# A change to a kernel

A Trainium2 kernel in raw Bass. Each change is traced through the code before it is run; then its result is given, and at the end why.

## The inputs

From the reference program:

~~~python
D_MODEL = 1024
BATCH = 1
SEQ = 512
DEPTH = 2
GRID_W = 64
CTX_LEN = 256
N_MIXERS = 2
HEAD_DIM = 64
N_Q_HEADS = D_MODEL // HEAD_DIM
N_KV_HEADS = N_Q_HEADS // 4
GQA_GROUP = N_Q_HEADS // N_KV_HEADS
Q_DIM = N_Q_HEADS * HEAD_DIM
KV_DIM = N_KV_HEADS * HEAD_DIM
WINDOW = 128
ATTN_BLOCK = 128
ROPE_THETA = 10000.0
ROPE_AXIS_DIM = HEAD_DIM // 2
CONV_WIDTH = 3
D_FF_DENSE = 2816
N_EXPERTS = 8
TOP_K = 2
D_FF_EXPERT = 3584
MOE_BLOCK = 128
LN_EPS = 1e-5
MASK_VALUE = -1e30
DEEPNORM_ALPHA = (2 * DEPTH) ** 0.25
DEEPNORM_BETA = (8 * DEPTH) ** -0.25
N_ATTN_LAYERS = (DEPTH + N_MIXERS - 1) // N_MIXERS
N_CONV_LAYERS = DEPTH // N_MIXERS
N_DENSE_LAYERS = (DEPTH + 1) // 2
N_MOE_LAYERS = DEPTH // 2
kernel_name = 'hybrid_window_gqa_shortconv_moe_dit'
_drawn_inputs = setup_inputs
def setup_inputs(seed: int = 0) -> dict:
    key = jax.random.key(seed)
    ks = jax.random.split(key, 22)
    D = D_MODEL
    def nrm(k, shape, scale):
        return jax.random.normal(k, shape, jnp.float32) * scale
    return {
        'x': nrm(ks[0], (BATCH, SEQ, D), 1.0),
        'c': nrm(ks[1], (BATCH, D), 1.0),
        'ctx': nrm(ks[2], (BATCH, CTX_LEN, D), 1.0),
        'c_ctx': nrm(ks[3], (D,), 1.0),
        'w_mod': nrm(ks[4], (DEPTH, D, 6 * D), 0.5 * D ** -0.5),
        'b_mod': nrm(ks[5], (DEPTH, 6 * D), 0.01),
        'ln_g': 1.0 + nrm(ks[6], (DEPTH, 2, D), 0.02),
        'ln_b': nrm(ks[7], (DEPTH, 2, D), 0.02),
        'attn_w_qkv': nrm(ks[8], (N_ATTN_LAYERS, D, Q_DIM + 2 * KV_DIM), D ** -0.5),
        'attn_w_o': nrm(ks[9], (N_ATTN_LAYERS, Q_DIM, D), Q_DIM ** -0.5 * DEEPNORM_BETA),
        'attn_sink': nrm(ks[10], (N_ATTN_LAYERS, N_Q_HEADS), 0.5),
        'conv_w_in': nrm(ks[11], (N_CONV_LAYERS, D, 3 * D), D ** -0.5),
        'conv_w': nrm(ks[12], (N_CONV_LAYERS, CONV_WIDTH, D), CONV_WIDTH ** -0.5),
        'conv_w_out': nrm(ks[13], (N_CONV_LAYERS, D, D), D ** -0.5 * DEEPNORM_BETA),
        'ffn_w1': nrm(ks[14], (N_DENSE_LAYERS, D, D_FF_DENSE), D ** -0.5),
        'ffn_w3': nrm(ks[15], (N_DENSE_LAYERS, D, D_FF_DENSE), D ** -0.5),
        'ffn_w2': nrm(ks[16], (N_DENSE_LAYERS, D_FF_DENSE, D), D_FF_DENSE ** -0.5 * DEEPNORM_BETA),
        'moe_router': nrm(ks[17], (N_MOE_LAYERS, D, N_EXPERTS), D ** -0.5),
        'moe_w1': nrm(ks[18], (N_MOE_LAYERS, N_EXPERTS, D, D_FF_EXPERT), D ** -0.5),
        'moe_w3': nrm(ks[19], (N_MOE_LAYERS, N_EXPERTS, D, D_FF_EXPERT), D ** -0.5),
        'moe_w2': nrm(ks[20], (N_MOE_LAYERS, N_EXPERTS, D_FF_EXPERT, D), D_FF_EXPERT ** -0.5 * DEEPNORM_BETA),
    }
def setup_inputs(seed=0):
    import zlib
    import numpy as np
    out = dict(_drawn_inputs(seed))
    spreads = {}
    factors = {'ctx': 6.689, 'c_ctx': 3.238, 'b_mod': 6.411, 'attn_sink': 64.0}
    for name, (base, spread) in spreads.items():
        noise = np.random.default_rng([zlib.crc32(name.encode()), seed]).standard_normal(out[name].shape)
        drawn = base * np.exp(spread * noise) if base else spread * noise
        out[name] = __import__('jax').numpy.asarray(drawn.astype(out[name].dtype))
    for name, factor in factors.items():
        out[name] = (out[name] * factor).astype(out[name].dtype)
    return out
~~~

## The kernel

This version passes the check below. Parts that the changes do not touch are left out, as marked.

~~~python
from contextlib import ExitStack, contextmanager
import concourse.bass as bass
from concourse import mybir
F32 = mybir.dt.float32
F32R = mybir.dt.float32r
I32 = mybir.dt.int32
U32 = mybir.dt.uint32
ALU = mybir.AluOpType
ACT = mybir.ActivationFunctionType
AX = mybir.AxisListType
P = 128
D = 1024
KD = D // P
T = 512
CTX = 256
HD = 64
NH = 16
NKV = 4
FF = 2816
NE = 8
FE = 3584
UNIT = 2048
BLK = 128
NBLK = T // BLK
WIN = 3 * BLK
NKEY = CTX + WIN
FF_PARTS = (8, 6, 8)
GROUPS = FE // 512
# ... lines 29 to 34 stand in the diff
MASKED = -1e30
DOWN6 = ([0, 1], [2, 3, 4], [5, 6, 7])
NPAIR = NBLK * NH // 2
# ... lines 38 to 44 left out
MOD_A = 8
MOD_E = 12
MOD_B = 4
# ... lines 48 to 57 left out
N_RC = 272
class Turns:
    def __init__(self):
        self.at, self.levels = {}, []
    def n(self, key):
        v = self.at.get(key, 0) + 1
        self.at[key] = v
        for i, per in self.levels:
            if per.get(key):
                v = i * per[key] + v
        return v
    def skip(self, key, k):
        self.at[key] = self.at.get(key, 0) + k
# ... lines 71 to 74 left out
    def loop(self, eng, count, per, start=0):
        before = dict(self.at)
        with eng.Fori(start, start + count) if isinstance(count, int) else eng.Fori(0, count) as i:
            self.levels.append((i - start if start else i, per))
            yield i
            self.levels.pop()
        for key in set(per) | set(self.at):
            did = self.at.get(key, 0) - before.get(key, 0)
            assert did == per.get(key, 0), (key, did, per.get(key, 0))
            if isinstance(count, int):
                self.at[key] = before.get(key, 0) + count * did
def program(nc, small, xT_in, ctxT_in, rope, maskin, rconst, lnrow, w_mod, w_pre, w_moe, out):
    with ExitStack() as ctx:
        def sem(name):
            return ctx.enter_context(nc.semaphore(name))
        base = 16512
        limit = 229344
        cur = [base]
        def put(name, shape, dt, at=None):
            size = 4
            for s in shape[1:]:
                size *= s
            off = cur[0] if at is None else at
            t = nc.alloc_sbuf_tensor_at(name, shape, dt, offset=off)
            if at is None:
                cur[0] += size
                assert cur[0] <= limit, (name, cur[0])
            else:
                assert at + size <= limit, (name, at + size)
            return t
        RAW = [put(f"raw{i}", [P, UNIT], F32) for i in range(4)]
        o_hi = cur[0]
        HI = [put(f"hi{i}", [P, UNIT], F32R) for i in range(3)]
        o_lo = cur[0]
        LO = [put(f"lo{i}", [P, UNIT], F32R) for i in range(3)]
        o_xz = cur[0]
        XZ = put("xz", [P, KD, T], F32)
        o_ah = cur[0]
        AH = put("ah", [P, KD, T], F32R)
        o_al = cur[0]
        AL = put("al", [P, KD, T], F32R)
        SMALL = put("small", [P, N_SM], F32)
        MOD = put("mod", [P, 2, 2 * 48], F32)
# ... lines 118 to 123 stand in the diff
        LSUM = put("lsum", [P, NH], F32)
        ES = put("es", [P, NH], F32)
        RS = put("rs", [P, NH], F32)
        NSINK = put("nsink", [P, NH], F32)
        CWG = put("cwg", [P, 3, 2], F32)
        cur[0] = (cur[0] + 63) // 64 * 64
        r2 = cur[0]
        Q = put("q", [P, KD, T], F32, r2)
        CX = put("cx", [P, KD, CTX], F32, r2)
        K = put("k", [P, 2, T], F32, r2 + 16384)
# ... lines 134 to 164 left out
        assert r2 + 47104 + 28672 <= limit and r2 + 45152 <= o
        HF = put("hf", [P, KD, T], F32, o_ah)
        HT = put("ht", [P, 4, D], F32, o_al)
        XTH = put("xth", [P, KD, CAP], F32R, o_xz)
        XTL = put("xtl", [P, KD, CAP], F32R, o_xz + 8192)
        XR = put("xr", [P, 4, D], F32, r2)
        RAW += [put(f"raw{i}", [P, UNIT], F32, r2 + 16384 + 8192 * (i - 4)) for i in (4, 5)]
        XG = put("xg", [P, 2, D], F32, r2 + 32768)
        HH = put("hh", [P, 2, CAP], F32R, r2 + 40960)
# ... lines 174 to 179 stand in the diff
        LOB = put("lob", [P, 2, KD, 256], F32R, o_al)
        HI5 = put("hi5", [P, UNIT], F32R, r2 + 49152)
        LO5 = put("lo5", [P, UNIT], F32R, r2 + 57344)
        RT = put("rt", [P, N_RC], F32, r2 + 45088)
        ZT = put("zt", [P, D], F32, r2 + 46176)
# ... lines 185 to 189 left out
        MSB = put("msb", [P, 2 * MOD_B, 256], F32, r2 + 50272)
        o = r2 + 65536
        LG = put("lg", [P, 4, NE], F32, o + 1088)
        MX = put("mx", [P, 4, 8], F32, o + 1216)
        IX = put("ix", [P, 4, 8], U32, o + 1344)
        IXF = put("ixf", [P, 4, 2], F32, o + 1472)
        OH = put("oh", [P, 2, 4, NE], F32, o + 1504)
        MM = put("mm", [P, 4, NE], F32, o + 1760)
        DD = put("dd", [P, 4, 4], F32, o + 1888)
# ... lines 199 to 213 stand in the diff
        YG = [[put(f"yg{i}{c}", [P, D], F32, base + 16384 + 8192 * i + 4096 * c) for c in range(2)] for i in range(2)]
        ZF = [put(f"zf{i}", [P, D], F32, base + 32768 + 4096 * i) for i in range(4)]
        BST = put("bst", [P, 2, 6], F32, base + 49152)
# ... lines 217 to 223 stand in the diff
        raw_used = [sem(f"raw_used{i}") for i in range(6)]
        hi_ready = [sem(f"hi_ready{i}") for i in range(6)]
        unit_done = [sem(f"unit_done{i}") for i in range(3)]
        pair_free = [sem(f"pair_free{i}") for i in range(3)]
        modw_in, pool_step, mod_sums = sem("w_mod_in"), sem("pool_step"), sem("mod_sums")
        mod_full, mrow_ready = sem("mod_full"), sem("mrow_ready")
        mod_free = sem("mod_free")
        silp_zero, sel_ready, alpha_done, cg_ready = map(sem, ("silp_zero", "sel_ready", "alpha_done", "cg_ready"))
        dve_step = sem("dve_step")
        silc_ready, idr_ready = sem("silc_ready"), sem("idr_ready")
        xz_ready, hf_ready = sem("xz_ready"), sem("hf_ready")
        tmp_ready, ah_ready, al_ready = map(sem, ("tmp_ready", "ah_ready", "al_ready"))
        ctx_tmp, cxh_ready, cxl_ready = map(sem, ("ctx_tmp", "cxh_ready", "cxl_ready"))
        kv_ready, rope_done = sem("kv_ready"), sem("rope_done")
        mid_done, s_full, nm_ready, pr_ready = sem("mid_scores_done"), sem("scores_full"), sem("max_ready"), sem("probs_ready")
        pt_full, pta_ready, ptd_ready, av_done = map(sem, ("pt_full", "pta_ready", "ptd_ready", "av_done"))
        sa_ready, es_ready, rs_ready, rb_full = map(sem, ("sink_arg_ready", "sink_exp_ready", "rsum_ready", "rsum_rows_full"))
        rrow_ready, nt_ready, oh_ready, ol_ready = map(sem, ("rsum_rows_ready", "attn_out_ready", "oh_ready", "ol_ready"))
        z_ready, sq_ready, stats_in, stats_full, m2_ready, var_ready, sd_ready = map(sem, (
            "z_ready", "sq_ready", "stats_in", "stats_full", "m2_ready", "var_ready", "sd_ready"))
        sg_ready, f_ready, fh_ready, fl_ready = map(sem, ("silu_ready", "f_ready", "fh_ready", "fl_ready"))
        cs_ready, yc_ready = sem("cs_ready"), sem("yc_ready")
        lg_full, mask_ready, pos_full, gate_in, gate_exp = map(sem, (
            "logits_full", "choice_ready", "pos_full", "gate_in", "gate_exp"))
        tr_full, tr_free = sem("rows_full"), sem("rows_free")
        dest_ready, routed = sem("dest_ready"), sem("routed")
        zero_ready, zeroed, scattered = sem("zero_ready"), sem("zeroed"), sem("scattered")
# ... lines 251 to 256 stand in the diff
        dg_ready, g2_full, g2_ready = sem("dg_ready"), sem("g2_full"), sem("g2_ready")
        yg_in = [sem(f"yg_in{i}") for i in range(2)]
        yg_free = sem("yg_free")
        z_part, n_ready, zg_ready, out_last = map(sem, ("z_part", "n_ready", "zg_ready", "out_last"))
        v_ready, sdf_ready, out_ready, out_done = map(sem, ("v_ready", "sdf_ready", "out_ready", "out_done"))
# ... lines 262 to 264 left out
        ident = sm("ident")
# ... lines 266 to 274 left out
        def raw8(s):
            return RAW[s][:].rearrange("p (k n) -> p k n", k=KD)
# ... lines 277 to 279 left out
        def ring_per(units):
            per = {}
            for r in SLOT[units]:
# ... lines 283 to 294 stand in the diff
        def times(per, n):
            return {k: v * n for k, v in per.items()}
        def window(b):
# ... lines 298 to 400 left out
        def attention_pe(pe):
# ... lines 402 to 404 left out
            def scores(s):
# ... lines 406 to 408 left out
                first, last = win[0] * BLK, (win[-1] + 1) * BLK
                def part(f, c, n, keys):
                    rows_ = slice(HD * f, HD * f + HD)
# ... lines 412 to 439 left out
            def row_sums(t):
                pe.wait_ge(rs_ready, t + 1)
                for q in range(2):
                    for f in range(2):
                        h = batch_cols(t).start + 2 * q + f
                        ins = pe.matmul(PSF[HD * f:HD * f + HD, ROWS_AT + q * BLK:ROWS_AT + (q + 1) * BLK],
                                        RS[:, h:h + 1].to_broadcast([P, HD]), ident, start=True, stop=True,
                                        skip_group_check=True, tile_position=(0, HD * f))
                return ins
            def turn(p, g):
# ... lines 450 to 455 left out
            def values(p, chunks):
                b, kp, n = p // 8, p % 8 // 4, n_keys(p)
                for c in chunks:
                    for f in range(2):
# ... lines 460 to 462 left out
                        ins = pe.matmul(PS[HD * f:HD * f + HD, 7, (p % 2) * BLK:(p % 2 + 1) * BLK], v,
                                        PTS[p % 2][:, n * f + c, :], start=(c == 0), stop=(c == n - 1),
                                        skip_group_check=True, tile_position=(0, HD * f))
# ... lines 466 to 500 left out
        def _(sp):
            t = Turns()
            sp.dma_start(SMALL[:], small).then_inc(small_in, 16)
            def load(slot, src):
                sp.wait_ge(raw_used[slot], t.n(("raw", slot)))
                sp.dma_start(RAW[slot][:], src).then_inc(raw_loaded[slot], 16)
# ... lines 507 to 515 left out
            sp.dma_start(COS[:], rope[:, 0:T]).then_inc(rope_in, 16)
            sp.dma_start(SIN[:], rope[:, T:2 * T]).then_inc(rope_in, 16)
# ... lines 518 to 523 left out
            for name, count, units in SEGMENTS[2:]:
                per = {k: v for k, v in ring_per(units).items() if k[0] == "raw"}
                if count > 1:
                    with t.loop(sp, count, per) as i:
                        for j, r in enumerate(SLOT[units]):
                            load(r, w_pre[bass.ds(i * units + (u0 + j), 1), :, :].rearrange("o p n -> (o p) n"))
                else:
                    for j, r in enumerate(SLOT[units]):
                        load(r, w_pre[u0 + j])
                u0 += count * units
# ... lines 534 to 564 stand in the diff
            for i in range(4):
                sp.wait_ge(out_ready, i + 1) if i < 3 else sp.wait_ge(out_last, 1)
                sp.dma_start(outv[i], ZF[i][:]).then_inc(out_done, 16)
            sp.wait_ge(out_done, 64)
        @block.gpsimd
        def _(pool):
            pool.wait_ge(ol_ready, 4 * NBLK)
            pool.dma_start(RT[:], rconst).then_inc(rc_in, 16)
            pool.wait_ge(zero_ready, 1)
            with pool.Fori(0, N_ROWS // P) as a:
                pool.dma_start(xg_d[bass.ds(a * P, P), :], ZT[:]).then_inc(zeroed, 16)
            with pool.Fori(NE * CAP // P, N_ROWS // P) as a:
                pool.dma_start(yg_d[bass.ds(a * P, P), :], ZT[:]).then_inc(zeroed, 16)
            pool.wait_ge(zeroed, 16 * (N_ROWS + MAX_OVER * CAP) // P)
# ... lines 579 to 587 left out
            for u in range(n_units):
                n, slot = u // MOD_B, u % (2 * MOD_B)
# ... lines 590 to 594 left out
                pool.tensor_tensor(MT[:], w[:, 0:4], w[:, 4:8], ALU.add).then_inc(pool_step, 1)
# ... lines 596 to 598 left out
                pool.tensor_tensor(MT[:, 0:2], MT[:, 0:2], MT[:, 2:4], ALU.add).then_inc(pool_step, 1)
                pool.wait_ge(pool_step, u * 4 + 3)
                pool.tensor_tensor(MSB[:, slot:slot + 1, :], MT[:, 0:1, :], MT[:, 1:2, :], ALU.add).then_inc(pool_step, 1)
                pool.wait_ge(pool_step, u * 4 + 4)
                pool.sem_inc(mod_sums, 1)
            pool.sem_inc(raw_used[3], 1)
            pool.wait_ge(dest_ready, 1)
            pool.wait_ge(tr_free, 4)
            for c in range(2):
                for i in range(4):
                    pool.indirect_dma_start(xg_d[:, :], bass.IndirectOffsetOnAxis(ap=DI[:, c, i:i + 1], axis=0),
                                            HT[:, i, :], None).then_inc(scattered, 16)
            pool.wait_ge(scattered, 16 * 8)
# ... lines 612 to 623 stand in the diff
            with pool.Fori(0, NE - 1) as e:
# ... lines 625 to 644 stand in the diff
                pool.wait_ge(n_ready, i + 1)
                pool.tensor_tensor(ZF[i][:], ZF[i][:], LNR[:, 0, :], ALU.mult).then_inc(zg_ready, 1)
                pool.wait_ge(zg_ready, i + 1)
                pool.tensor_tensor(ZF[i][:], ZF[i][:], LNR[:, 1, :], ALU.add).then_inc(out_ready, 1)
        @block.scalar
        def _(act):
            t = Turns()
            def full_split(r, h):
                act.wait_ge(raw_loaded[r], t.n(("raw", r)) * 16)
                act.wait_ge(unit_done[h], t.n(("hs", h)))
                act.activation(HI[h][:], RAW[r][:], ACT.Copy).then_inc(hi_ready[h], 1)
            def done(h):
                act.wait_ge(unit_done[h], t.n(("ud", h)) + 1)
            for s in raw_used:
                act.sem_inc(s, 1)
            for s in unit_done:
                act.sem_inc(s, 1)
            for s in pair_free:
# ... lines 663 to 668 stand in the diff
            act.wait_ge(silp_zero, 1)
            act.activation(SILP[:, :, 0:2], sm("cc").rearrange("p (k v) -> p k v", v=2), ACT.Silu).then_inc(silc_ready, 1)
            act.activation(IDR[:], ident, ACT.Copy).then_inc(idr_ready, 1)
            def mod_row(p):
                act.wait_ge(raw_used[2 * (p % 2) + 1], 2 + p // 2)
                act.activation(MP[p][:], PS[:, p, :], ACT.Copy).then_inc(mrow_ready, 1)
# ... lines 675 to 680 left out
            def mod_part(e):
                act.wait_ge(raw_used[3], 4 + e)
                act.wait_ge(mod_full, 1)
                act.activation(MP[e][:], PS[:, 6, :], ACT.Copy).then_inc(mrow_ready, 1)
            cnt = {"tmp": 0}
# ... lines 686 to 720 left out
            for name, count, units in SEGMENTS:
# ... lines 722 to 759 left out
                for j, h in enumerate(svs):
# ... lines 761 to 767 left out
                    if name == "kv" and j == 1:
# ... lines 769 to 774 left out
                        act.sem_inc(pair_free[2], 1)
# ... lines 776 to 784 left out
                if name == "co":
                    layer_norm(3)
                    for k in range(KD):
                        act.wait_ge(tmp_ready, cnt["tmp"] + k + 1)
                        act.activation(HF[:, k, :], XZ[:, k, :], ACT.Identity, bias=COEF[:, 3, 1, k:k + 1],
                                       scale=COEF[:, 3, 0, k:k + 1]).then_inc(hf_ready, 1)
                        act.wait_ge(hf_ready, k + 1)
                        scale_x(3, k)
# ... lines 793 to 799 stand in the diff
            high(1)
            act.wait_ge(gate_in, 1)
            act.activation(DD[:, 1, :], DD[:, 0, :], ACT.Exp).then_inc(gate_exp, 1)
            for i in range(8):
                act.wait_ge(tr_full, i + 1)
                dst = HT[:, i, :] if i < 4 else XR[:, i - 4, :]
                act.activation(dst.rearrange("p (b n) -> p b n", b=2), PS[:, 2 + 2 * (i % 2):4 + 2 * (i % 2), :],
                               ACT.Copy).then_inc(tr_free, 1)
            act.wait_ge(tr_free, 8)
            act.sem_inc(pair_free[1], 1)
            act.sem_inc(pair_free[2], 1)
            act.wait_ge(routed, 1)
            act.wait_ge(unit_done[2], t.n(("hs", 2)))
            act.preload_act_table(ACT.Silu)
            def silu(q):
                act.wait_ge(up_done[q], t.n(("up", q)))
# ... lines 816 to 821 stand in the diff
                act.wait_ge(xt_full, t.n("xt"))
                act.activation(XTH[:, 2 * q:2 * q + 2, :].rearrange("p k n -> p (k n)"), PS[:, q, :],
                               ACT.Copy).then_inc(xth_ready, 1)
            def result(r):
                act.wait_ge(y_full, r)
                act.wait_ge(ys_free, r)
                act.activation(YS[:, 0, :].rearrange("p (b n) -> p b n", b=2), PS[:, 4:6, :], ACT.Copy).then_inc(ys_a, 1)
# ... lines 829 to 852 left out
            turn = dict(RAW_TURN)
            turn.update({("up", 0): 1, ("up", 1): 1, "ht": 2})
            turn_e = times(turn, GROUPS)
            turn_e["xt"] = 4
# ... lines 857 to 860 left out
            with t.loop(act, NE - 1, turn_e) as e:
                with t.loop(act, GROUPS - 1, turn):
                    group()
                group(e + 1)
# ... lines 865 to 870 stand in the diff
                    for j in range(5):
                        high(j)
                    for i in range(4):
                        token_tiles(i)
                    with t.loop(act, GROUPS - 1, turn):
# ... lines 876 to 878 left out
            act.activation(G2R[:].rearrange("p (b n) -> p b n", b=2), PS[:, 0:2, :], ACT.Copy).then_inc(g2_ready, 1)
            for i in range(4):
                act.wait_ge(yg_in[i % 2], 32 * (i // 2 + 1))
                act.activation(ZF[i][:], YG[i % 2][0][:], ACT.Copy, scale=GA[:, 0, i:i + 1]).then_inc(z_part, 1)
# ... lines 883 to 885 left out
        def _(dve):
            t = Turns()
            def step(ins):
                ins.then_inc(dve_step, 1)
                dve.wait_ge(dve_step, t.n("step"))
# ... lines 891 to 896 left out
            def mod_batch(n):
                first = MOD_A + MOD_E + n * MOD_B
# ... lines 899 to 1011 left out
            for name, count, units in SEGMENTS:
# ... lines 1013 to 1026 left out
                elif name == "q":
                    per = dict(ringp)
                    per.update({"step": 6, "rope": 4, ("rel", id(pair_free[0])): 1, ("rel", id(pair_free[1])): 1})
                    with t.loop(dve, count, per) as i:
                        for j, h in enumerate(svs):
# ... lines 1032 to 1035 left out
                            for c in range(2):
                                dst = Q[:, bass.ds(i * 4 + (2 * j + c), 1), :].rearrange("p o n -> p (o n)")
# ... lines 1038 to 1099 left out
                else:
# ... lines 1101 to 1109 left out
                    tiles = DOWN6 if name == "dn1" else [[2 * j, 2 * j + 1] for j in range(4)]
# ... lines 1111 to 1113 left out
                    for j, h in enumerate(svs):
# ... lines 1115 to 1118 left out
                        for k in tiles[j]:
                            bank = k % 4
                            ins = residual(k, PS[:, bank, :], gate)
                            if lastpart:
# ... lines 1123 to 1125 left out
                                if k % 2:
                                    dve.sem_inc(pair_free[bank // 2], 1)
                                sums(k)
                            else:
                                step(ins)
                                if k % 2:
                                    dve.sem_inc(pair_free[bank // 2], 1)
                    if lastpart:
                        stage = {"o": 1, "dn2": 2, "co": 3}[name]
                        norm_start(stage)
                        dve.sem_inc(mod_free, 1)
# ... lines 1137 to 1140 left out
                        else:
                            for k in range(KD):
                                dve.tensor_tensor(XZ[:, k, :], XZ[:, k, :], RSTD[:], ALU.mult).then_inc(tmp_ready, 1)
# ... lines 1144 to 1150 stand in the diff
            dve.tensor_copy(LG[:, 0:2, :], PS[:, 0:2, 0:NE])
            step(dve.tensor_copy(LG[:, 2:4, :], PS[:, 6:8, 0:NE]))
            dve.sem_inc(pair_free[0], 1)
# ... lines 1154 to 1162 left out
            dve.tensor_tensor(MM[:], OH[:, 0], OH[:, 1], ALU.add).then_inc(mask_ready, 1)
            dve.tensor_tensor(DD[:, 0, :], MX[:, :, 1], MX[:, :, 0], ALU.subtract).then_inc(gate_in, 1)
            dve.wait_ge(gate_exp, 1)
            step(dve.tensor_scalar(DD[:, 2, :], DD[:, 1, :], 1.0, None, ALU.add))
            step(dve.reciprocal(GA[:, 0, :], DD[:, 2, :]))
            step(dve.tensor_tensor(GA[:, 1, :], DD[:, 1, :], GA[:, 0, :], ALU.mult))
            dve.wait_ge(pos_full, 1)
            step(dve.tensor_copy(RF[:, 0:8], PS[:, 0, 32:40]))
# ... lines 1171 to 1176 stand in the diff
                dve.tensor_tensor(PB[:, i, :], PS[:, 0, 8 * i:8 * i + 8], RT[:, 264:272], ALU.add)
                ins = dve.tensor_tensor(PT1[:, i, :], PT1[:, i, :], ADJ[:], ALU.mult)
            step(ins)
            dve.sem_inc(pair_free[0], 1)
            step(dve.tensor_tensor(PB[:], PB[:], PT1[:], ALU.add))
            for c in range(2):
                step(dve.tensor_tensor(PT1[:], OH[:, c], PB[:], ALU.mult))
                step(dve.tensor_reduce(DF[:, c, :], PT1[:], AX.X, ALU.add))
            dve.tensor_copy(DI[:], DF[:]).then_inc(dest_ready, 1)
            step(dve.tensor_copy(RF[:, 11:12], OV[:, 1, 7:8]))
# ... lines 1187 to 1193 stand in the diff
                dve.wait_ge(se_ready, t.n("se"))
                dve.tensor_tensor(HE[:], SE[:], up_view(q, 1), ALU.mult).then_inc(he_ready, 1)
            def hidden(q):
                dve.wait_ge(hh_ready, t.n("hh"))
                dve.tensor_tensor(HL[:].rearrange("p a n -> p (a n)"), PS[:, 2 * q, :],
                                  HH[:].rearrange("p a n -> p (a n)").bitcast(F32), ALU.subtract).then_inc(hl_ready, 1)
# ... lines 1200 to 1205 stand in the diff
            def result(r):
                dve.wait_ge(y_full, r)
                dve.wait_ge(ys_free, r)
                dve.tensor_copy(YS[:, 1, :].rearrange("p (b n) -> p b n", b=2), PS[:, 6:8, :]).then_inc(ys_b, 1)
# ... lines 1210 to 1234 left out
            turn = {("hs", h): 1 for _, h in WHERE.values()}
# ... lines 1236 to 1251 left out
            n_over = dve.value_load(RI[0:1, 11:12], min_val=0, max_val=MAX_OVER)
# ... lines 1253 to 1298 left out
        def _(pe):
# ... lines 1300 to 1326 left out
            def mod_unit(r, outs):
                pe.wait_ge(raw_loaded[r], t.n(("raw", r)) * 16)
                for k in range(KD):
                    j = 32 * (k % 4)
                    ins = pe.matmul(outs[j:j + 32, :], SILP[:, k, :], raw8(r)[:, k, :], start=(k < 4), stop=(k >= 4),
                                    skip_group_check=True, tile_position=(0, j))
# ... lines 1333 to 1354 left out
            def mod_cols(e):
# ... lines 1356 to 1358 left out
                for c in range(4):
                    at = 4 * e + c
                    ins = pe.matmul(PS[:, 7, at:at + 1], MP[e][:, c * P:(c + 1) * P], SEL[:, 0:1], start=True, stop=True,
                                    skip_group_check=True)
# ... lines 1363 to 1378 left out
            for name, count, units in SEGMENTS:
# ... lines 1380 to 1384 left out
                if name == "kv":
                    for r, h, j in pos:
# ... lines 1387 to 1400 left out
                        else:
                            pair(2)
                            for m in range(6):
                                bank, col = 3 + m // 2, (m % 2) * 256
# ... lines 1405 to 1480 left out
            def rows(i):
# ... lines 1482 to 1485 left out
                src = HF if i < 4 else XZ
# ... lines 1487 to 1499 left out
            for j in range(4):
                ins = pe.matmul(PS[:, 0, 32:40], ones, MM[:, j, :], start=(j == 0), stop=(j == 3),
                                skip_group_check=True)
# ... lines 1503 to 1507 left out
            def arrived(j):
                r, _ = WHERE[j]
                pe.wait_ge(raw_used[r], t.n(("raw", r)) + 1)
            def token_tiles(i):
                q = XT_ORDER[i]
                for k in (2 * q, 2 * q + 1):
                    for s in range(2):
# ... lines 1515 to 1524 stand in the diff
                    for i, k in enumerate(ks):
                        if r is not None and s == 0 and i % 2 == 0:
                            pe.wait_ge(xtl_ready, r * 4 - (3 - i // 2))
# ... lines 1528 to 1545 stand in the diff
                        for b in range(2):
                            ins = three(PS[:, 4 + 2 * s + b, :], HH[:, k, cols_], HL[:, k, cols_],
                                        hi[:, k, b * 512:(b + 1) * 512], lo[:, k, b * 512:(b + 1) * 512],
                                        first and k == 0, True)
# ... lines 1550 to 1598 stand in the diff
                                skip_group_check=True)
            ins.then_inc(g2_full, 1)
def kernel(**inputs):
# ... lines 1602 to 1619 left out
    up = np.stack([w1, w3], axis=2).reshape(FF // P, P, UNIT)
# ... lines 1621 to 1631 left out
    for name, count, units in SEGMENTS:
# ... lines 1633 to 1644 left out
    def put(name, v):
        lo, hi = SM[name]
        small[:, lo:hi] = v.reshape(P, hi - lo)
# ... lines 1648 to 1687 left out
~~~

## The check

Each version is built for the chip and then run in the instruction-level simulator with its race detector on. The run must end, and the outputs must be finite and agree with the reference within bounds. A version can fail by a data race, a semaphore race, a deadlock, NaN or inf, wrong values, a read of memory that it has not written, or a refusal by the build. The simulator fills memory that was never written with NaN and refuses most reads of bytes that still belong to an earlier tile. The race detector takes semaphore waits and drains, with what follows from them, as order. Queue order serves between TensorE's matmuls and transposes, except in the row-tile case below; on another engine it does not order a compute instruction's write after an earlier compute instruction's read, whatever the distance. It also counts as data races, when nothing orders them, two engines on one PSUM bank and 32-partition quadrant, reads included; two matmuls from different row tiles of one tiling mode into one bank and quadrant; and two Pool instructions in which different Q7 cores both read or both write the same 16 partitions, the cores being counted from each operand's start partition. A wait on an engine's compute instruction covers its earlier compute instructions. Most reads of SBUF or PSUM bytes last written under another tensor's name are refused, padding included.

## Change 1, to the kernel above

~~~diff
--- before.py
+++ after.py
@@ -29,6 +29,9 @@
 CAP = 256
 MAX_OVER = 2 * T // (CAP + 1)
 N_ROWS = (NE + MAX_OVER) * CAP
+PIECE = 32
+PIECES = 2
+N_YROWS = N_ROWS + NE * PIECES * PIECE
 ALPHA = 4 ** 0.25
 EPS = 1e-5
 SCALE = HD ** -0.5
@@ -118,6 +121,7 @@
         COEF = put("coef", [P, 4, 4, KD], F32)
         CG = put("cg", [P, KD], F32)
         SILC = put("silc", [P, KD, 2], F32)
+        o_idr = cur[0]
         IDR = put("idr", [P, P], F32R)
         NRM = put("nrm", [P, NH], F32)
         NM = put("nm", [P, NH], F32)
@@ -174,6 +178,8 @@
         HL = put("hl", [P, 2, CAP], F32R, r2 + 43008)
         SE = put("se", [P, 2, CAP], F32, r2 + 45056)
         HE = put("he", [P, 2, CAP], F32, r2 + 47104)
+        RAWP = [put("rawp0", [P, 2, KD, 256], F32, base), put("rawp1", [P, 2, KD, 256], F32, r2 + 16384)]
+        HTF = put("htf", [P, 2, PIECES * PIECE], F32, o_idr)
         HIA = put("hia", [P, 2, KD, 256], F32R, o_hi)
         LOA = put("loa", [P, 2, KD, 256], F32R, o_lo)
         HIB = put("hib", [P, 2, KD, 256], F32R, o_ah)
@@ -199,15 +205,19 @@
         PB = put("pb", [P, 4, NE], F32, o + 1952)
         PT1 = put("pt1", [P, 4, NE], F32, o + 2080)
         DF = put("df", [P, 2, 4], F32, o + 2208)
-        RF = put("rf", [P, 16], F32, o + 2240)
-        OV = put("ov", [P, 3, NE], F32, o + 2304)
-        ADJ = put("adj", [P, NE], F32, o + 2400)
+        OV = put("ov", [P, 3, NE], F32, o + 2240)
+        ADJ = put("adj", [P, NE], F32, o + 2336)
+        RF = put("rf", [P, 28], F32, o + 2368)
+        BEYOND = put("beyond", [P, 4, NE], F32, o)
+        SHIFT = put("shift", [P, 2, NE], F32, o + 128)
+        XTF = put("xtf", [P, KD, PIECES * PIECE], F32, o)
         YS = put("ys", [P, 2, D], F32, r2 + 68608)
-        o = r2 + 68000 // 32 * 32
+        o = r2 + 68096
         DI = put("di", [P, 2, 4], U32, o)
         GA = put("ga", [P, 2, 4], F32, o + 32)
-        RI = put("ri", [P, 16], I32, o + 64)
-        assert o + 128 <= limit
+        RI = put("ri", [P, 28], I32, o + 64)
+        DIY = put("diy", [P, 2, 4], U32, o + 192)
+        assert o + 224 <= r2 + 68608
         LNR = put("lnr", [P, 2, D], F32, base)
         G2R = put("g2r", [P, D], F32, base + 8192)
         DG = put("dg", [P, KD, P], F32, base + 12288)
@@ -217,7 +227,7 @@
         BAG = put("bag", [P, 4], F32, base + 49280)
         PS = ctx.enter_context(nc.psum_tensor("ps", [P, 8, 512], F32))
         xg_d = nc.dram_tensor("dispatched_x", [N_ROWS, D], F32).ap()
-        yg_d = nc.dram_tensor("expert_y", [N_ROWS, D], F32).ap()
+        yg_d = nc.dram_tensor("expert_y", [N_YROWS, D], F32).ap()
         small_in, xin, cxin, rope_in, mask_in, rc_in, lnr_in = map(sem, (
             "small_in", "x_in", "ctx_in", "rope_in", "mask_in", "routing_const_in", "lnrow_in"))
         raw_loaded = [sem(f"raw_loaded{i}") for i in range(6)]
@@ -251,6 +261,9 @@
         ht_full = sem("ht_full")
         xg_in, xt_full, xth_ready, xtl_ready = map(sem, ("xg_in", "xt_full", "xth_ready", "xtl_ready"))
         se_ready, he_ready, hh_ready, hl_ready = map(sem, ("se_ready", "he_ready", "hh_ready", "hl_ready"))
+        load_turn = sem("load_turn")
+        up_raw_free = [sem("up_first_raw_free"), sem("up_second_raw_free")]
+        down_raw_free = [sem("down_first_raw_free"), sem("down_second_raw_free")]
         up_done = [sem("up_first_done"), sem("up_second_done")]
         y_full, ys_a, ys_b, ys_free, y_out = map(sem, ("y_full", "ys_a", "ys_b", "ys_free", "y_out"))
         y_done, pool_turn = sem("expert_y_done"), sem("pool_turn")
@@ -283,12 +296,15 @@
                 for key in ("raw", "hs", "ud"):
                     per[(key, r)] = per.get((key, r), 0) + 1
             return per
-        WHERE = {0: (0, 0), 1: (1, 1), 5: (2, 5), 2: (3, 3), 3: (4, 4), 4: (5, 2)}
+        WHERE = {0: (0, 0), 1: (1, 1), 5: (2, 5), 4: (3, 2), 2: (4, 3), 3: (5, 4)}
+        RAW_OF = {0: RAWP[0][:, 0], 1: RAWP[0][:, 1], 2: RAWP[1][:, 0], 3: RAWP[1][:, 1], 4: raw8(3), 5: raw8(2)}
+        FREED = {0: up_raw_free[0], 2: up_raw_free[1], 4: down_raw_free[0], 5: down_raw_free[1]}
         HI_OF = {0: HIA[:, 0], 1: HIA[:, 1], 2: HIB[:, 0], 3: HIB[:, 1], 4: HI[2][:].rearrange("p (k n) -> p k n", k=KD),
                  5: HI5[:].rearrange("p (k n) -> p k n", k=KD)}
         LO_OF = {0: LOA[:, 0], 1: LOA[:, 1], 2: LOB[:, 0], 3: LOB[:, 1], 4: LO[2][:].rearrange("p (k n) -> p k n", k=KD),
                  5: LO5[:].rearrange("p (k n) -> p k n", k=KD)}
         RAW_TURN = {("raw", r): 1 for r in range(6)}
+        LOAD_TURN = {**RAW_TURN, **{("freed", j): 1 for j in FREED}}
         XT_ORDER = (0, 1, 3, 2)
         def up_view(q, half):
             return PS[:, 2 * q:2 * q + 2, 256 * half:256 * half + 256]
@@ -534,31 +550,38 @@
             t.skip(("raw", 3), 1)
             def unit(i):
                 return w_moe[bass.ds(i, 1), :, :].rearrange("o p n -> (o p) n") if not isinstance(i, int) else w_moe[i]
+            def expert_unit(j, src):
+                if j in FREED:
+                    sp.wait_ge(FREED[j], t.n(("freed", j)))
+                    sp.sem_inc(load_turn, 1)
+                slot = WHERE[j][0]
+                sp.wait_ge(raw_used[slot], t.n(("raw", slot)))
+                sp.dma_start(RAW_OF[j].rearrange("p k n -> p (k n)"), src).then_inc(raw_loaded[slot], 16)
             def first_units(at, units):
                 for j in units:
-                    load(WHERE[j][0], unit(at + j))
+                    expert_unit(j, unit(at + j))
             def next_units(at):
                 for j in (0, 1):
-                    load(WHERE[j][0], unit(at + (6 + j)))
-                load(WHERE[5][0], unit(at + 5))
+                    expert_unit(j, unit(at + (6 + j)))
+                expert_unit(5, unit(at + 5))
                 for j in (2, 3, 4):
-                    load(WHERE[j][0], unit(at + (6 + j)))
-            first_units(0, (0, 1, 2))
+                    expert_unit(j, unit(at + (6 + j)))
+            first_units(0, (0, 1, 4))
             sp.wait_ge(stats_in, 3)
-            first_units(0, (3, 4))
+            first_units(0, (2, 3))
             sp.wait_ge(routed, 1)
             sp.wait_ge(xg_in, 16)
-            with t.loop(sp, NE * GROUPS - 1, RAW_TURN) as g:
+            with t.loop(sp, NE * GROUPS - 1, LOAD_TURN) as g:
                 next_units(g * 6)
-            load(WHERE[5][0], unit((NE * GROUPS - 1) * 6 + 5))
+            expert_unit(5, unit((NE * GROUPS - 1) * 6 + 5))
             n_over = sp.value_load(RI[0:1, 11:12], min_val=0, max_val=MAX_OVER)
             with sp.If(n_over > 0):
-                with t.loop(sp, n_over, times(RAW_TURN, GROUPS)) as x:
+                with t.loop(sp, n_over, times(LOAD_TURN, GROUPS)) as x:
                     e = sp.value_load(RI[0:1, bass.ds(x + 8, 1)], min_val=0, max_val=NE - 1)
                     first_units(e * (6 * GROUPS), (0, 1, 2, 3, 4))
-                    with t.loop(sp, GROUPS - 1, RAW_TURN) as g:
+                    with t.loop(sp, GROUPS - 1, LOAD_TURN) as g:
                         next_units(e * (6 * GROUPS) + g * 6)
-                    load(WHERE[5][0], unit(e * (6 * GROUPS) + (6 * GROUPS - 1)))
+                    expert_unit(5, unit(e * (6 * GROUPS) + (6 * GROUPS - 1)))
             sp.wait_ge(y_done, 1)
             sp.dma_start(LNR[:], lnrow.rearrange("p (a n) -> p a n", a=2)).then_inc(lnr_in, 16)
             outv = out[0].rearrange("(t p) d -> t p d", p=P)
@@ -612,12 +635,19 @@
             def rows(buf, i):
                 at = slice(i * CAP, (i + 1) * CAP) if isinstance(i, int) else bass.ds(i * CAP, CAP)
                 return buf[at, :].rearrange("(s p) n -> p s n", p=P)
-            def store(i, n):
+            def store(i, n, landed, pieces):
                 pool.wait_ge(ys_a, n + 1)
                 pool.wait_ge(ys_b, n + 1)
                 pool.sem_inc(pool_turn, 1)
                 pool.dma_start(rows(yg_d, i), YS[:]).then_inc(y_out, 16)
-                pool.wait_ge(y_out, n * 16)
+                if pieces:
+                    at = i * (PIECES * PIECE) + N_ROWS
+                    for c in range(4):
+                        dst = yg_d[bass.ds(at, PIECES * PIECE), c * 256:(c + 1) * 256]
+                        pool.dma_start(dst.rearrange("(a p) n -> p a n", a=PIECES),
+                                       YS[c * PIECE:(c + 1) * PIECE, 1, 0:512].rearrange("p (a n) -> p a n", a=PIECES)
+                                       ).then_inc(y_out, 16)
+                pool.wait_ge(y_out, landed)
                 pool.sem_inc(ys_free, 1)
             pool.wait_ge(routed, 1)
             pool.dma_start(XG[:], rows(xg_d, 0)).then_inc(xg_in, 16)
@@ -625,20 +655,22 @@
                 pool.wait_ge(xt_full, e * 4 + 4)
                 pool.sem_inc(pool_turn, 1)
                 pool.dma_start(XG[:], rows(xg_d, e + 1)).then_inc(xg_in, 16)
-                store(e, e + 1)
-            store(NE - 1, NE)
+                store(e, e + 1, e * 80 + 80, True)
+            pool.sem_inc(xg_in, 16)
+            store(NE - 1, NE, NE * 80, True)
             n_over = pool.value_load(RI[0:1, 11:12], min_val=0, max_val=MAX_OVER)
             with pool.If(n_over > 0):
+                pool.wait_ge(xt_full, NE * 4 + 4)
                 with pool.Fori(0, n_over) as x:
                     pool.dma_start(XG[:], rows(xg_d, x + NE)).then_inc(xg_in, 16)
-                    store(x + NE, x + (NE + 1))
+                    store(x + NE, x + (NE + 1), x * 16 + (NE * 80 + 16), False)
             pool.sem_inc(y_done, 1)
             for i in range(4):
                 if i >= 2:
                     pool.wait_ge(yg_free, i - 1)
                 for c in range(2):
                     pool.indirect_dma_start(YG[i % 2][c][:, :], None, yg_d[:, :],
-                                            bass.IndirectOffsetOnAxis(ap=DI[:, c, i:i + 1], axis=0)
+                                            bass.IndirectOffsetOnAxis(ap=DIY[:, c, i:i + 1], axis=0)
                                             ).then_inc(yg_in[i % 2], 16)
             pool.wait_ge(lnr_in, 16)
             for i in range(3):
@@ -663,6 +695,8 @@
                 act.sem_inc(s, 1)
             act.sem_inc(mod_free, 1)
             act.sem_inc(ys_free, 1)
+            for s in up_raw_free + down_raw_free:
+                act.sem_inc(s, 1)
             act.sem_inc(ys_a, 1)
             act.wait_ge(small_in, 16)
             act.activation(SILC[:].rearrange("p k v -> p (k v)"), sm("cc"), ACT.Silu)
@@ -793,7 +827,7 @@
             def high(j):
                 r, h = WHERE[j]
                 act.wait_ge(raw_loaded[r], t.n(("raw", r)) * 16)
-                act.activation(HI_OF[j], raw8(r), ACT.Copy).then_inc(hi_ready[h], 1)
+                act.activation(HI_OF[j], RAW_OF[j], ACT.Copy).then_inc(hi_ready[h], 1)
             act.wait_ge(unit_done[0], t.n(("hs", 0)))
             high(0)
             act.wait_ge(unit_done[1], t.n(("hs", 1)))
@@ -816,6 +850,8 @@
                 act.activation(SE[:], up_view(q, 0), ACT.Silu).then_inc(se_ready, 1)
             def hidden(q):
                 act.wait_ge(ht_full, t.n("ht"))
+                act.activation(HTF[:], PS[:, 2 * q, :].rearrange("p (k n) -> p k n", k=2)[:, :, P:P + PIECES * PIECE],
+                               ACT.Copy)
                 act.activation(HH[:].rearrange("p a n -> p (a n)"), PS[:, 2 * q, :], ACT.Copy).then_inc(hh_ready, 1)
             def token_tiles(i):
                 q = XT_ORDER[i]
@@ -865,6 +901,7 @@
             with t.loop(act, GROUPS - 1, turn):
                 group()
             last_group(NE)
+            t.skip("xt", 4)
             n_over = act.value_load(RI[0:1, 11:12], min_val=0, max_val=MAX_OVER)
             with act.If(n_over > 0):
                 with t.loop(act, n_over, turn_e) as x:
@@ -1144,7 +1181,7 @@
             def low_part(j):
                 r, h = WHERE[j]
                 dve.wait_ge(hi_ready[h], t.n(("hs", h)))
-                dve.tensor_tensor(LO_OF[j], raw8(r), HI_OF[j].bitcast(F32), ALU.subtract).then_inc(raw_used[r], 1)
+                dve.tensor_tensor(LO_OF[j], RAW_OF[j], HI_OF[j].bitcast(F32), ALU.subtract).then_inc(raw_used[r], 1)
             low_part(0)
             low_part(1)
             dve.wait_ge(lg_full, 1)
@@ -1171,6 +1208,7 @@
             step(dve.tensor_scalar(OV[:, 0, :], RF[:, 0:8], float(CAP), None, ALU.is_gt))
             step(dve.tensor_tensor_scan(OV[:, 1, :], RT[:, 0:8], OV[:, 0, :], 0.0, ALU.mult, ALU.add))
             step(dve.tensor_scalar(ADJ[:], OV[:, 1, :], float(CAP), float((NE - 2) * CAP), ALU.mult, ALU.add))
+            dve.tensor_scalar(BEYOND[:].rearrange("p t e -> p (t e)"), PS[:, 0, 0:32], float(P), None, ALU.is_ge)
             dve.tensor_scalar(PT1[:].rearrange("p t e -> p (t e)"), PS[:, 0, 0:32], float(CAP), None, ALU.is_ge)
             step(dve.tensor_tensor(ADJ[:], ADJ[:], RT[:, 264:272], ALU.subtract))
             for i in range(4):
@@ -1187,7 +1225,24 @@
             for x in range(MAX_OVER):
                 step(dve.tensor_scalar(OV[:, 2, :], OV[:, 1, :], float(x), None, ALU.is_le))
                 step(dve.tensor_reduce(RF[:, 8 + x:9 + x], OV[:, 2, :], AX.X, ALU.add))
-            step(dve.tensor_copy(RI[:, 0:12], RF[:, 0:12]))
+            cnt = RF[:, 0:8]
+            for i, low_end in enumerate((P, P + PIECE)):
+                step(dve.tensor_scalar(SHIFT[:, 0, :], cnt, float(low_end), None, ALU.is_gt))
+                step(dve.tensor_scalar(SHIFT[:, 1, :], cnt, float(low_end + PIECE), None, ALU.is_le))
+                step(dve.tensor_tensor(RF[:, 12 + 8 * i:20 + 8 * i], SHIFT[:, 0, :], SHIFT[:, 1, :], ALU.mult))
+            step(dve.tensor_copy(RI[:], RF[:]))
+            step(dve.tensor_tensor(SHIFT[:, 0, :], RF[:, 12:20], RF[:, 20:28], ALU.add))
+            step(dve.tensor_scalar(SHIFT[:, 1, :], RT[:, 264:272], PIECES * PIECE / CAP - 1.0, float(N_ROWS - P),
+                                   ALU.mult, ALU.add))
+            step(dve.tensor_tensor(SHIFT[:, 0, :], SHIFT[:, 0, :], SHIFT[:, 1, :], ALU.mult))
+            for i in range(4):
+                ins = dve.tensor_tensor(BEYOND[:, i, :], BEYOND[:, i, :], SHIFT[:, 0, :], ALU.mult)
+            step(ins)
+            step(dve.tensor_tensor(PB[:], PB[:], BEYOND[:], ALU.add))
+            for c in range(2):
+                step(dve.tensor_tensor(PT1[:], OH[:, c], PB[:], ALU.mult))
+                step(dve.tensor_reduce(DF[:, c, :], PT1[:], AX.X, ALU.add))
+            step(dve.tensor_copy(DIY[:], DF[:]))
             dve.wait_ge(tr_free, 8)
             dve.sem_inc(routed, 1)
             def gated(q):
@@ -1200,6 +1255,8 @@
             def token_tiles(i):
                 q = XT_ORDER[i]
                 dve.wait_ge(xth_ready, t.n("xth"))
+                dve.tensor_copy(XTF[:, 2 * q:2 * q + 2, :],
+                                PS[:, q, :].rearrange("p (k n) -> p k n", k=2)[:, :, P:P + PIECES * PIECE])
                 dve.tensor_tensor(XTL[:, 2 * q:2 * q + 2, :].rearrange("p k n -> p (k n)"), PS[:, q, :],
                                   XTH[:, 2 * q:2 * q + 2, :].rearrange("p k n -> p (k n)").bitcast(F32),
                                   ALU.subtract).then_inc(xtl_ready, 1)
@@ -1515,10 +1572,22 @@
                         ins = pe.transpose(PS[:, q, (k % 2) * CAP + s * P:(k % 2) * CAP + (s + 1) * P],
                                            XG[:, s, k * P:(k + 1) * P], ident)
                 ins.then_inc(xt_full, 1)
-            def up(q, tiles, r=None):
+            def up(q, tiles, pieces, r=None):
                 for j in (2 * q, 2 * q + 1):
                     arrived(j)
                 hi, lo = ((HIA, LOA), (HIB, LOB))[q]
+                if pieces and r is not None:
+                    pe.wait_ge(xtl_ready, r * 4)
+                for a in range(pieces):
+                    outs = PS[:, 2 * q + 1, :].rearrange("p (h n) -> p h n", h=2)[:, :, 64 * a:64 * a + 64]
+                    for k in range(KD):
+                        for c in range(4):
+                            at = slice(c * PIECE, (c + 1) * PIECE)
+                            ins = pe.matmul(outs[at], XTF[:, k, a * PIECE:(a + 1) * PIECE],
+                                            RAWP[q][:, :, k, 64 * c:64 * c + 64], start=(k == 0), stop=(k == KD - 1),
+                                            skip_group_check=True, tile_position=(0, c * PIECE))
+                if pieces:
+                    ins.then_inc(up_raw_free[q], 1)
                 ks = [k for i in XT_ORDER for k in (2 * i, 2 * i + 1)] if r is not None else list(range(KD))
                 for s in range(tiles):
                     cols_ = slice(s * P, (s + 1) * P)
@@ -1528,18 +1597,35 @@
                         ins = three(PS[:, 2 * q + s, :], XTH[:, k, cols_], XTL[:, k, cols_],
                                     hi[:, :, k, :], lo[:, :, k, :], i == 0, i == KD - 1)
                 ins.then_inc(up_done[q], 1)
-            def turn_hidden(q, tiles):
+            def turn_hidden(q, tiles, pieces):
                 pe.wait_ge(he_ready, t.n("he"))
+                for a in range(pieces):
+                    for c in range(4):
+                        to = slice(64 * (c % 2), 64 * (c % 2) + 64)
+                        col = (c // 2) * CAP + P + a * PIECE
+                        pe.matmul(PS[to, 2 * q, col:col + PIECE], HE[:, 1, 64 * a:64 * a + 64],
+                                  ident[:, c * PIECE:(c + 1) * PIECE], start=True, stop=True, skip_group_check=True,
+                                  tile_position=(0, 64 * (c % 2)))
                 for k in range(2):
                     for s in range(tiles):
                         ins = pe.transpose(PS[:, 2 * q, k * CAP + s * P:k * CAP + (s + 1) * P],
                                            HE[:, s, k * P:(k + 1) * P], ident)
                 ins.then_inc(ht_full, 1)
-            def down(q, tiles, first=False):
+            def down(q, tiles, pieces, first=False):
                 arrived(4 + q)
                 pe.wait_ge(hl_ready, t.n("hl"))
                 hi = (HI[2], HI5)[q][:].rearrange("p (k n) -> p k n", k=2)
                 lo = (LO[2], LO5)[q][:].rearrange("p (k n) -> p k n", k=2)
+                raw = RAW[WHERE[4 + q][0]][:].rearrange("p (k n) -> p k n", k=2)
+                for a in range(pieces):
+                    for k in range(2):
+                        for c in range(4):
+                            at = slice(c * PIECE, (c + 1) * PIECE)
+                            ins = pe.matmul(PS[at, 6, 256 * a:256 * a + 256], HTF[:, k, a * PIECE:(a + 1) * PIECE],
+                                            raw[:, k, 256 * c:256 * c + 256], start=(first and a == 0 and k == 0),
+                                            stop=True, skip_group_check=True, tile_position=(0, c * PIECE))
+                if pieces:
+                    ins.then_inc(down_raw_free[q], 1)
                 for k in range(2):
                     for s in range(tiles):
                         cols_ = slice(s * P, (s + 1) * P)
@@ -1550,49 +1636,58 @@
                 return ins
             turn = {("raw", r): 1 for r in range(6)}
             turn.update({"he": 2, "hl": 2})
-            def expert(tiles, r, more):
-                up(0, tiles, r)
-                turn_hidden(0, tiles)
-                up(1, tiles)
+            def expert(tiles, pieces, r, following=True):
+                rows_ = (tiles, pieces)
+                if not pieces:
+                    for s in up_raw_free + down_raw_free:
+                        pe.sem_inc(s, GROUPS)
+                up(0, *rows_, r)
+                turn_hidden(0, *rows_)
+                up(1, *rows_)
                 pe.wait_ge(ys_a, r)
                 pe.wait_ge(ys_b, r)
-                down(0, tiles, True)
-                turn_hidden(1, tiles)
+                down(0, *rows_, True)
+                turn_hidden(1, *rows_)
                 with t.loop(pe, GROUPS - 1, turn):
-                    up(0, tiles)
-                    down(1, tiles)
-                    turn_hidden(0, tiles)
-                    up(1, tiles)
-                    down(0, tiles)
-                    turn_hidden(1, tiles)
-                if more:
+                    up(0, *rows_)
+                    down(1, *rows_)
+                    turn_hidden(0, *rows_)
+                    up(1, *rows_)
+                    down(0, *rows_)
+                    turn_hidden(1, *rows_)
+                if following:
                     pe.wait_ge(xg_in, r * 16 + 16)
                     for i in range(3):
                         token_tiles(i)
-                down(1, tiles).then_inc(y_full, 1)
-                if more:
+                down(1, *rows_).then_inc(y_full, 1)
+                if following:
                     token_tiles(3)
-            def either(e, r, more):
-                count = pe.value_load(RI[0:1, bass.ds(e, 1)], min_val=0, max_val=T)
-                saved = dict(t.at)
-                with pe.If(count < P + 1):
-                    expert(1, r, more)
-                t.at = saved
-                with pe.If(count > P):
-                    expert(2, r, more)
             pe.wait_ge(xg_in, 16)
             for i in range(4):
                 token_tiles(i)
-            with t.loop(pe, NE - 1, times(turn, GROUPS)) as e:
-                either(e, e + 1, True)
-            either(NE - 1, NE, False)
+            with t.loop(pe, NE, times(turn, GROUPS)) as e:
+                count = pe.value_load(RI[0:1, bass.ds(e, 1)], min_val=0, max_val=T)
+                one_piece = pe.value_load(RI[0:1, bass.ds(e + 12, 1)], min_val=0, max_val=1)
+                two_pieces = pe.value_load(RI[0:1, bass.ds(e + 20, 1)], min_val=0, max_val=1)
+                saved = dict(t.at)
+                with pe.If(count < P + 1):
+                    expert(1, 0, e + 1)
+                t.at = dict(saved)
+                with pe.If(one_piece > 0):
+                    expert(1, 1, e + 1)
+                t.at = dict(saved)
+                with pe.If(two_pieces > 0):
+                    expert(1, 2, e + 1)
+                t.at = dict(saved)
+                with pe.If(count > P + PIECES * PIECE):
+                    expert(2, 0, e + 1)
             n_over = pe.value_load(RI[0:1, 11:12], min_val=0, max_val=MAX_OVER)
             with pe.If(n_over > 0):
                 with t.loop(pe, n_over, times(turn, GROUPS)) as x:
-                    pe.wait_ge(xg_in, x * 16 + 16 * (NE + 1))
+                    pe.wait_ge(xg_in, x * 16 + 16 * (NE + 2))
                     for i in range(4):
                         token_tiles(i)
-                    expert(2, x + (NE + 1), False)
+                    expert(2, 0, x + (NE + 1), False)
             pe.wait_ge(dg_ready, 1)
             for k in range(KD):
                 ins = pe.matmul(PS[:, k // 4, (k % 4) * P:(k % 4 + 1) * P], mean_w, DG[:, k, :], start=True, stop=True,
~~~

### Trace

1. Hunks in order.
   - Constants: PIECE=32, PIECES=2, and N_YROWS = N_ROWS + 512.
   - New SBUF names: HTF over IDR, RAWP over raw slots 0/1 and 4/5, and BEYOND, SHIFT and XTF at `o`. OV, ADJ, RF, DI, GA and RI move; DIY is new.
   - Semaphores: load_turn, two up_raw_free, two down_raw_free.
   - WHERE moves units 4, 2, 3 to raw slots 3, 4, 5.
   - SP: loads also wait for FREED.
   - Pool: four extra stores per expert, an extra xg_in increment, gathers through DIY.
   - Act: HTF copy, an xt skip, initial increments.
   - DVE: flags, DIY and the XTF copy.
   - PE: fp32 matmuls on 32-token pieces, and four branches per expert.

2. Space, from r2+65536. OV is 2240..2336, ADJ ..2368, and RF (28 words) ..2480, which is r2+68016. DI starts at r2+68096, RI at +64 takes 112 bytes up to +176, and DIY is +192..+224. That ends at r2+68320, below YS at r2+68608. HTF is 2·64·4 = 512 bytes, the same as IDR. RAWP[0] is 16384 bytes, exactly raw0 and raw1. RAWP[1] ends at r2+32768, where XG starts. RI columns 0..7, 8..10, 11, 12..19 and 20..27 are all written in RF before the copy (MAX_OVER = 1024//257 = 3).

3. Does XTF (o..o+2048) destroy live routing data? It covers LG, OH, MM, DD and the start of PB. Its first DVE write follows `xth_ready`, hence xg_in, hence `routed`. The last PB and OH reads are inside `step(...)`, and PE's reads of MM precede pos_full. GA, DI and RI lie elsewhere. The occupants of o..o+1088 before BEYOND are in lines left out. IDR's last reader is also left out, so neither is guessed at.

4. Raw names: the DMA writes RAW_OF[j], and `high`, `low_part` and PE read the same RAWP tensors. For units 4 and 5 all use RAW[3] and RAW[2]. The split indices h are unchanged (0,1,3,4,2,5). PE's `arrived` follows DMA, Act, DVE, raw_used, so piece reads of raw data are ordered after the load.

5. Row mapping. For an expert with 129..192 choices, the shift is RT·(64/256−1) + N_ROWS−128 with RT = 256e. Row 256e+pos becomes N_ROWS+64e+(pos−128). The stores go to `i*64+N_ROWS`, so they agree. The flags (128,160] and (160,192], with `<129` and `>192`, cover each count once. DF is rewritten only after later steps have covered the DI copy's read.

6. Piece up-projection. outs is bank 2q+1, quadrant c, columns 64a..64a+63 in each half. Partition 32c+t holds hidden 64c+n. `start=(k==0)` for a=1 clears bits over bank × quadrant, but piece 0 is complete and its data stays. Readers of bank 1 or 3 are past: `xtl_ready >= 4r` at an expert's start, he_ready in later groups. The matmuls use all 128 rows, so no two row tiles meet.

7. Turning: out[m,n] = HE[32c+n, 1, 64a+m], put at partition 64(c%2)+m, chunk c//2. That is hidden 64c+m, as the down weights need. Columns 128..191 per chunk do not meet the transposes' 0..127. HTF is written by Act before HH, and hh_ready then hl_ready cover it. The next HTF write waits for a later ht_full, which covers PE's reads.

8. Piece down: bank 6, columns 256a, quadrant c. For the first group, start is set only for a=0,k=0. It clears the whole bank in that quadrant, so a=1 overwrites and k=1 accumulates; later groups add. YS[32c+t,1,256a+n] goes to row 32a+t, column 256c+n. Bank 7 holds older finite data, and the rows fed by it are never gathered.

9. Counters. y_out per expert is 16+64 = 80, so the waits are 80(e+1), then 640+16(x+1). xg_in: eight DMAs give 128, and `pool.sem_inc(xg_in, 16)` gives 144. PE's r=8 wait is 144, so the added trip is fed. Does that increment race the wait for 128? It follows store(6), whose y_full comes after PE's r=7 wait for 128. Overflow waits start at 160. Dummy tiles raise xt_full to 36, Act skips 4, and DVE's xth_ready and xtl_ready stay at 32. Pool waits for xt_full 36 before overwriting XG.

10. Deadlock over FREED? Values start at 1. Load of j0 for group G+1 waits for G+2, supplied by up(0) of group G. j5 of group G needs G+1, from down(1) of group G−1. j2 needs up(1) of G, and j4 needs down(0) of G. Each supplier needs only units loaded before. An expert without pieces gives 7 at its start. After 56 groups the value is 57, and the first overflow load waits for exactly 57. No cycle appears. `he` and `hl` are 14 per expert = 2·7, and each raw slot is 7.

11. Transition from a piece expert to one without pieces: can `pe.sem_inc(s, GROUPS)` pass an unfinished piece matmul? For up_raw_free and down_raw_free[0], a later he_ready or hl_ready wait on PE has already proved completion. For down_raw_free[1], the last piece matmul is in the closing `down(1)`. After it PE issues only main matmuls, token_tiles(3) and register loads, with no wait on its own completion. The Trainium skill's PSUM page says a sequencer increment is not a completion signal. SP's wait for G+1 could therefore, in principle, be met by the 7 before the matmul's 1, and the j5 DMA could overwrite RAW[2].

12. Weighing step 11. The matmul's increment precedes the 7 in PE's program, with eight or more main products and two or more transposes between. The check's rule, that a wait on an engine's compute instruction covers its earlier compute instructions, would take the increment as covering the matmul if it counts as such an instruction. The matmul's increment also brings the value to G+1 by itself. SP reaches this wait only after j0 and j1 of the next group, which need raw_used from DVE. Whether DVE makes those before the result copy is in lines left out. On silicon this is a narrow gap; in the check it is the one real doubt.

13. Legality: HTF and XTF copies read PSUM from Act and DVE with 4-byte types. Piece matmuls pair fp32 with fp32, output starts at 0/32/64/96 match tile_position, and no output crosses a bank. Pool touches no PSUM.

14. Forecast: layouts, flags, counts and waits agree throughout. The riskiest new access is the j5 load over RAW[2] against the piece read; `ins.then_inc(down_raw_free[q], 1)` followed by SP's FREED wait closes it, except for the sequencer increment at a piece-to-plain transition. A pass is somewhat likelier than a race report there.

Verdict before the run: it passes the check (chance of passing: 60 in 100).

### Result

The version failed with a semaphore race.

~~~text
SemaphoreRace: SP (I-461) waits for semaphore $208 down_second_raw_free >= 15, which can be met by PE (I-8732) (incremented it to 15) and also by PE (I-9383) (incremented it to 22): on hardware the wait may pass after either.
~~~

## Trying a fix

Step 11 found it. PE I-8732 is the closing piece matmul of `down(1)`, raising `down_second_raw_free` from 14 to 15; PE I-9383 is the next plain expert's `pe.sem_inc(s, GROUPS)`, 15 to 22; SP I-461 is the `FREED[5]` wait for 15.

~~~diff
--- before.py
+++ after.py
@@ -1641,4 +1641,5 @@
                 if not pieces:
                     for s in up_raw_free + down_raw_free:
+                        pe.wait_ge(s, r * GROUPS - (GROUPS - 1))
                         pe.sem_inc(s, GROUPS)
                 up(0, *rows_, r)
~~~

Before expert r each of the four semaphores holds 1 + 7(r-1) = 7r-6, exactly the new wait, overflow experts included (57 for r = 9). The increment of 7 is thereby ordered after every earlier one. The awaited increments are Act's first and PE's own earlier ones, so no cycle arises, and no space changes. The remaining risk is a second fault hidden behind this one, such as a name or bank conflict in left-out lines. Chance of passing: 80 in 100.

The patched version stopped with an error in the simulator.

~~~text
RuntimeError: Attempt to update semaphore #196 xg_in but it's being used by a software dma
~~~

### A second try, on top of the first

The first fault is gone from the report; another that it hid, or that stopped the run sooner, now shows. Semaphore $196 `xg_in` is the completion count of Pool's XG loads, which are software DMAs, and the change's `pool.sem_inc(xg_in, 16)` updates it from an instruction: the only such mixture printed. The line supplied the step from 128, eight loads, to the 144 that PE awaits at r = 8 for its added trip. A repair can supply that step as a DMA's own completion. A ninth load of rows NE*CAP onward, which exist and are zeroed beforehand, does so. It overwrites XG, so it must follow `xt_full` >= 32, the end of the eighth set of transposes; that also puts it after PE's wait for 128.

~~~diff
--- before.py
+++ after.py
@@ -657,5 +657,6 @@
                 pool.dma_start(XG[:], rows(xg_d, e + 1)).then_inc(xg_in, 16)
                 store(e, e + 1, e * 80 + 80, True)
-            pool.sem_inc(xg_in, 16)
+            pool.wait_ge(xt_full, NE * 4)
+            pool.dma_start(XG[:], rows(xg_d, NE)).then_inc(xg_in, 16)
             store(NE - 1, NE, NE * 80, True)
             n_over = pool.value_load(RI[0:1, 11:12], min_val=0, max_val=MAX_OVER)
~~~

Only DMAs now raise `xg_in`: 8 loads give 128, the ninth 144, and overflow loads start at 160, as PE expects. PE reaches `xt_full` 32 without needing the ninth load, so no cycle arises. The wait for 36 orders the first overflow load after the ninth has landed and been read. No space changes. The remaining risk is a later fault, in the overflow part or the gathers through DIY, that no run has yet shown. Chance of passing: 77 in 100.

The patched version passed the check.

The pass confirms that both reported faults are gone; the patched version was not run on a chip. The waits cure the race, and the ninth load removes the mixed use. The wait is needed only for `down_raw_free[1]`; on the other three semaphores, whose last piece increments earlier waits cover, it adds order that no run tested alone. Given up are PE running ahead at a plain expert's start, and one DMA into XG whose data is never used.

## Why change 1 failed

An increment that a wait did not count is safe when it is ordered after that wait, or after the increments that the wait counted. The check follows both kinds of order. At a piece-to-plain transition neither held: no PE wait covered the last piece matmul's completion before the lump. The new wait supplies the second kind. After a plain expert the earlier lump is not a matmul's completion, and program order serves. Before the change `up_raw_free` and `down_raw_free` did not exist, and each load's own wait was on `raw_used` alone.

Chip harm is possible but not run. After a piece expert, 14 + 7 = 21 could pass the wait before the last piece matmul finishes reading `RAW[2]`, since the Trainium skill's PSUM page says a sequencer increment is no completion signal. This supposes that SP reaches the wait that early, which depends on where DVE's `raw_used` increments stand in lines left out. After a plain expert no piece read is at risk.

The second run shows the simulator's rule: an instruction may not update a semaphore that a software DMA uses. Before the change only Pool's loads raised `xg_in`.

The trace in hindsight. Step 11 stood at the right lines, `pe.sem_inc(s, GROUPS)` against SP's `sp.wait_ge(FREED[j], ...)`, and rightly singled out `down_raw_free[1]` at a piece-to-plain transition. Step 12 then weakened the finding. It leaned on the rule that a wait on an engine's compute instruction covers its earlier compute instructions, but that rule says what a met wait covers, not which of two increments may meet it, and the report is about the second. It also argued that "The matmul's increment also brings the value to G+1 by itself", which is only one of the two increments that can meet SP's wait. The instructions between the two make the wrong order unlikely and do not exclude it.

In `next_units` SP first loads units 0 and 1 of the following group, and unit 0 there needs 16 on `up_first_raw_free`, which at this transition the same `pe.sem_inc(s, GROUPS)` supplies. So that wait does not hold SP back until the closing piece matmul is done. Whether `raw_used` does is, as step 12 says, in lines left out. Step 14 kept the doubt, even naming a race report, but judged a pass likelier.

Step 9 asked whether `pool.sem_inc(xg_in, 16)` could race the wait for 128, and did not ask whether a semaphore that software DMAs raise may be updated by an instruction at all.

To carry over. When a branch credits a semaphore with a lump in place of per-trip increments, check that the lump is ordered after every wait that it could meet, or after the increments that those waits count, matmul completions included; reaching the right total is not enough. Check too what kind of instruction already raises that semaphore.
